# A change to a kernel

A Trainium2 kernel in raw Bass. Each change is traced through the code before it is run; then its result is given, and at the end why.

## The inputs

From the reference program:

~~~python
D_MODEL = 1024
BATCH = 1
SEQ = 1024
DEPTH = 2
DEC_BATCH = 1
DEC_SEQ = 32
PAST_LEN = 512
CHUNK = 64
HEAD_DIM = 64
MIX_WIDTH = D_MODEL
A_WIDTH = MIX_WIDTH // 2
N_HEADS_A = A_WIDTH // HEAD_DIM
N_KV_A = 2
GROUP_A = N_HEADS_A // N_KV_A
KV_WIDTH_A = N_KV_A * HEAD_DIM
WINDOW = 128
WINDOW_CHUNKS = WINDOW // CHUNK
SWA_CACHE = min(WINDOW, PAST_LEN)
ROPE_THETA = 10000.0
R_WIDTH = MIX_WIDTH - A_WIDTH
N_HEADS_R = R_WIDTH // HEAD_DIM
DECAY_LORA = max(32, int(round(1.8 * D_MODEL ** 0.5 / 32)) * 32)
AAA_LORA = max(32, int(round(1.8 * D_MODEL ** 0.5 / 32)) * 32)
GATE_LORA = max(32, int(round(0.6 * D_MODEL ** 0.8 / 32)) * 32)
RWKV_PROJ = 3 * R_WIDTH + DECAY_LORA + AAA_LORA + GATE_LORA
GN_EPS = 6.4e-4
IN_COLS = A_WIDTH + 2 * KV_WIDTH_A + RWKV_PROJ
MEM_LEN = 256
MEM_HEADS = 4
MEM_HEAD_DIM = 128
MEM_WIDTH = MEM_HEADS * MEM_HEAD_DIM
D_FF = -(-8 * D_MODEL // (3 * 256)) * 256
RMS_EPS = 1e-6
NEG_INF = -1e30
N_NORMS = 7
~~~

The reference program's inputs, by name, type and shape:

~~~text
x_prompt: float32 [1, 1024, 1024]
mem_prompt: float32 [1, 256, 1024]
x_sample: float32 [1, 32, 1024]
cache_swa_k: float32 [2, 1, 128, 2, 64]
cache_swa_v: float32 [2, 1, 128, 2, 64]
cache_mem_k: float32 [2, 1, 256, 4, 128]
cache_mem_v: float32 [2, 1, 256, 4, 128]
state_rwkv: float32 [2, 1, 8, 64, 64]
state_shift: float32 [2, 1, 1, 1824]
norm_gains: float32 [2, 7, 1024]
w_in: float32 [2, 1024, 2592]
attn_sink: float32 [2, 8]
shift_mu: float32 [2, 1824]
rwkv_vecs: float32 [2, 6, 512]
rwkv_rk: float32 [2, 8, 64]
rwkv_w2: float32 [2, 64, 512]
rwkv_a2: float32 [2, 64, 512]
rwkv_g2: float32 [2, 160, 512]
w_out: float32 [2, 1024, 1024]
w_mem_q: float32 [2, 1024, 512]
w_mem_kv: float32 [2, 1024, 1024]
w_mem_o: float32 [2, 512, 1024]
w_gate_up: float32 [2, 1024, 5632]
w_down: float32 [2, 2816, 1024]
~~~

## The kernel

This version passes the check below. Parts that the changes do not touch are left out, as marked.

~~~python
from contextlib import ExitStack
import numpy as np
import concourse.bass as bass
from concourse import mybir
F32 = mybir.dt.float32
F32R = mybir.dt.float32r
ALU = mybir.AluOpType
ACT = mybir.ActivationFunctionType
AX = mybir.AxisListType
P = 128
D_MODEL, SEQ, DEC_SEQ, DEPTH, PAST_LEN = 1024, 1024, 32, 2, 512
T = SEQ + DEC_SEQ
CH = 3
CW = T // CH
DB = D_MODEL // P
HEAD, CHUNK, WINDOW = 64, 64, 128
# ... lines 17 to 33 left out
C_ID, C_PERM, C_ONE, C_BD, C_BDM, C_CEN = (i * P for i in range(6))
# ... lines 35 to 38 left out
C_AE = 16 * P
# ... lines 40 to 42 left out
def constants():
# ... lines 44 to 61 left out
    for it in range(4):
        at = C_AE + it * 256
# ... lines 64 to 79 left out
def build(nc, io, ctx):
    def sb(name, shape, dt=F32):
        return ctx.enter_context(nc.sbuf_tensor(name, shape, dt))
    R1 = sb("R1", [P, DB, T])
# ... lines 84 to 87 left out
    WRAW = sb("WRAW", [P, 2, 1024])
    WH, WL = sb("WH", [P, 2, 1024], F32R), sb("WL", [P, 2, 1024], F32R)
    CST = sb("CST", [P, C_COLS])
# ... lines 91 to 95 left out
    AUX = sb("AUX", [P, 1088])
    PS = ctx.enter_context(nc.psum_tensor("PS", [P, 8 * 512], F32))
# ... lines 98 to 102 left out
    def S(name):
        if name.endswith("_psum"):
            name = "product_for_vector" if name in for_vector else "product_for_scalar"
        if name not in sems:
            sems[name] = ctx.enter_context(nc.semaphore(name))
        return sems[name]
    def give(e, *names):
        for name in names:
            e.sem_inc(S(name), 1)
    def bank(b, a=0, z=512):
# ... lines 113 to 123 left out
    def cst(at, w=P):
# ... lines 125 to 133 left out
    SC = r2flat[:, 3 * T:3 * T + 2048].rearrange("p (h k) -> p h k", h=8)
# ... lines 135 to 146 left out
    LTM, XXF = r2flat[:, 3 * T:3 * T + 1536], r2flat[:, 3 * T + 1536:3 * T + 2560]
    T1F = r2flat[:, 3 * T + 2560:3 * T + 3072]
    ATM = AUX[:, 768:1024].rearrange("p (x t) -> p x t", x=2)
    QS = tflat[:, 2560:2816].rearrange("p (x t) -> p x t", x=2)
    w0 = 6 * T
    US = r2flat[:, w0:w0 + 256].rearrange("p (x t) -> p x t", x=2)
    MVS = r2flat[:, w0 + 256:w0 + 512].rearrange("p (x t) -> p x t", x=2)
    ELF = r2flat[:, w0 + 512:w0 + 1536]
# ... lines 155 to 159 left out
    def heads(buf, at, n, tiles):
        return buf[0:n, at:at + 2 * tiles * n].rearrange("p (g t) -> p g t", g=2 * tiles)
    SBD = AUX[:, 0:128]
# ... lines 163 to 168 stand in the diff
    CV = xq[:, 1024:2048].rearrange("p (k d) -> p k d", k=2)
    CKR = xq[:, 2048:3072].rearrange("p (k d) -> p k d", k=2)
# ... lines 171 to 178 left out
    def _(e):
        def weight(slot, src, view=None):
            e.wait_ge(S(f"w_free{slot}"), 1)
            e.sem_inc(S(f"w_free{slot}"), -1)
            dst = WRAW[:, slot, :]
            e.dma_start(view(dst) if view else dst, src).then_inc(S(f"w_full{slot}"), 16)
# ... lines 185 to 190 left out
        with e.Fori(0, DEPTH) as l:
            stream(io["w_mem_kv"], l, 4)
            stream(io["w_in"], l, 2)
            for s in range(2):
                e.wait_ge(S(f"w_free{s}"), 1)
                e.sem_inc(S(f"w_free{s}"), -1)
                for g in range(2):
                    done = "k_part" if g == 0 else f"w_full{s}"
                    e.dma_start(WRAW[:, s, :].rearrange("p (k g n) -> p k g n", k=DB, g=2)[:, :, g, :],
                                w_block(io["w_in"], l, A_WIDTH + s * HEAD, HEAD)).then_inc(S(done), 16)
# ... lines 201 to 237 left out
    def _(e):
# ... lines 239 to 242 left out
        def moved(n=1):
            e.reg_add(due, due, 16 * n)
            e.wait_ge(S("moves"), e.snap(due, min_val=16))
            give(e, "moves_seen")
# ... lines 247 to 266 left out
        with e.Fori(0, DEPTH) as l:
# ... lines 268 to 330 left out
            def level_masks(u):
                _, n, tiles, levels = unit(u)
                mask = lambda at: CST[0:n, at:at + n].unsqueeze(1).broadcast_to([n, 2 * tiles, n])
                lt, xt = heads(LTM, 0, n, tiles), heads(XXF, 512, n, tiles)
                e.wait_ge(S("lt_ready"), 1)
                e.sem_inc(S("lt_ready"), -1)
                for s in range(levels):
                    e.wait_ge(S("elt_free"), 1)
                    e.sem_inc(S("elt_free"), -1)
                    e.tensor_tensor(heads(ELF, (s % 2) * 512, n, tiles), lt, mask(C_LV + s * P), ALU.mult).then_inc(S("elt_ready"), 1)
                    if s == 0:
                        e.tensor_tensor(xt, lt, mask(C_NU), ALU.mult).then_inc(S("pool_done"), 1)
                        e.wait_ge(S("pool_done"), 1)
# ... lines 344 to 367 stand in the diff
                moved()
                give(e, "y_saved")
            e.wait_ge(S("shc_ready"), 1)
            e.sem_inc(S("shc_ready"), -1)
            for g, out in ((0, "new_state_shift_prompt"), (1, "new_state_shift_sample")):
                o = lay(out).rearrange("a b c n -> (a b c) n")
                at = g * 64
                move(o[:, 0:14 * P].rearrange("a (b p) -> (a b) p", p=P), AUX[at:at + 14, 256:384])
                move(o[:, 14 * P:RWKV_PROJ], AUX[at + 14:at + 15, 256:288])
            moved(4)
# ... lines 378 to 404 left out
    def _(e):
        def claim(*banks):
            for b in banks:
                e.wait_ge(S(f"bank{b}"), 1)
                e.sem_inc(S(f"bank{b}"), -1)
        def transposes(items, b, name, base=0):
            claim(b)
            for n, (src, off) in enumerate(items):
                k, m = src.shape
                ins = e.matmul(PS[0:m, b * 512 + off:b * 512 + off + k], src, CST[0:k, C_ID:C_ID + k],
                               is_transpose=True, start=True, stop=True)
            ins.then_inc(S(name), 1)
# ... lines 417 to 452 left out
        with e.Fori(0, DEPTH) as l:
# ... lines 454 to 478 left out
            def att(i, n, slot, parts):
                tok = bass.ds(i, n)
# ... lines 481 to 488 left out
                for hs, h in enumerate(HS):
# ... lines 490 to 492 left out
                    for ks, nk, col in parts:
                        at = 1024 + hs * 256 + col
# ... lines 495 to 534 left out
            def by_token(u):
                t0, n, tiles, _ = unit(u)
                for x in range(tiles):
                    transposes([(R1[:, a, t0 + x * n:t0 + (x + 1) * n], o * P) for o, a in enumerate((0, 2, 3, 4))], x, "tm_psum")
            def scores(u, x):
                t0, n, _, _ = unit(u)
# ... lines 541 to 558 stand in the diff
                e.wait_ge(S("tm_ready"), 1)
                e.sem_inc(S("tm_ready"), -1)
# ... lines 561 to 563 left out
                claim(yb)
                for x in range(tiles):
                    for h in range(2):
                        e.matmul(PS[h * HEAD:(h + 1) * HEAD, yb * 512 + x * n:yb * 512 + (x + 1) * n], bkv(u)[0:n, x, 2, h * HEAD:(h + 1) * HEAD],
                                 heads(LTM, 1024, n, tiles)[:, 2 * x + h, :], start=(x == 0), stop=False, skip_group_check=True)
                claim(3)
                for x in range(tiles):
                    for h in range(2):
                        at = 1536 + x * P + h * HEAD
                        ins = e.matmul(PS[0:n, at:at + HEAD], heads(LTM, 512, n, tiles)[:, 2 * x + h, :], bkv(u)[0:n, x, 2, h * HEAD:(h + 1) * HEAD],
                                       start=True, stop=True)
                ins.then_inc(S("mv_psum"), 1)
            def level_left(u, s):
                _, n, tiles, _ = unit(u)
                e.wait_ge(S("elt_ready"), 1)
# ... lines 579 to 602 stand in the diff
            def solved(u):
                _, n, tiles, _ = unit(u)
# ... lines 605 to 611 stand in the diff
                                       xt[:, 2 * x + h, :], start=True, stop=True)
# ... lines 613 to 619 stand in the diff
                        ins = e.matmul(PS[0:n, at:at + HEAD], xt[:, 2 * x + h, :], MVS[0:n, x, h * HEAD:(h + 1) * HEAD], start=True, stop=True)
                ins.then_inc(S("q_psum"), 1)
            def chunk_u(u, c):
# ... lines 623 to 625 left out
                if c == 0:
                    e.wait_ge(S("pq_ready"), 1)
# ... lines 628 to 634 stand in the diff
            def chunk_state(u, c):
                _, n, _, _ = unit(u)
# ... lines 637 to 643 stand in the diff
                _, n, tiles, _ = unit(u)
                yb = (4, 7)[u % 2]
                for x in range(tiles):
                    for h in range(2):
                        ins = e.matmul(PS[h * HEAD:(h + 1) * HEAD, yb * 512 + x * n:yb * 512 + (x + 1) * n], US[0:n, x, h * HEAD:(h + 1) * HEAD],
                                       heads(tflat, 1536 + (u % 2) * 512, n, tiles)[:, 2 * x + h, :], start=False, stop=True, skip_group_check=True)
                ins.then_inc(S("y_psum"), 1)
            with e.Fori(0, PAIRS) as j:
# ... lines 652 to 663 left out
                for c in range(CH):
                    claim(3 + c)
# ... lines 666 to 669 left out
                for c in range(CH):
                    claim(c)
# ... lines 672 to 674 left out
                for c in range(CH):
                    claim(3 + c)
# ... lines 677 to 682 stand in the diff
                    if u > 0:
                        chunk_u(u - 1, 0)
# ... lines 685 to 693 stand in the diff
                        if u > 0 and s < 3:
# ... lines 695 to 701 left out
                def state_out():
                    e.wait_ge(S("state_ready"), 1)
                    e.sem_inc(S("state_ready"), -1)
                    transposes([(SBD, 0)], 0, "sio_psum")
# ... lines 706 to 716 stand in the diff
                    claim(c)
# ... lines 718 to 720 left out
                for c in range(CH):
                    claim(3 + c)
# ... lines 723 to 725 left out
            claim(0)
# ... lines 727 to 820 left out
    def _(e):
        def copy(dst, src):
            return e.copy(dst, src)
# ... lines 824 to 827 left out
        def evac(slot, dst, m=P, cw=CW, ch=CH, name="dense_psum", b0=None, then=True):
# ... lines 829 to 836 left out
                e.sem_inc(S("act_done"), -1)
# ... lines 838 to 840 left out
        def squares(src, n=T):
# ... lines 842 to 852 left out
                e.sem_inc(S("act_done"), -1)
# ... lines 854 to 869 left out
            e.sem_inc(S("act_done"), -1)
# ... lines 871 to 882 left out
        with e.Fori(0, DEPTH) as l:
# ... lines 884 to 888 left out
            e.sem_inc(S("act_done"), -1)
# ... lines 890 to 904 left out
                e.sem_inc(S("act_done"), -1)
# ... lines 906 to 915 left out
            def raw(m=P):
                def dst(c):
# ... lines 918 to 931 left out
            e.sem_inc(S("act_done"), -1)
            e.activation(SG1, SG1, ACT.Sigmoid).then_inc(S("act_done"), 1)
            e.wait_ge(S("act_done"), 1)
            e.sem_inc(S("act_done"), -1)
            e.activation(SG2[0:32, :], SG2[0:32, :], ACT.Sigmoid).then_inc(S("act_done"), 1)
            e.wait_ge(S("act_done"), 1)
            e.sem_inc(S("act_done"), -1)
            def att(i, n, slot, width, kts):
# ... lines 940 to 944 left out
                e.sem_inc(S("act_done"), -1)
# ... lines 946 to 952 left out
                for g in range(4):
# ... lines 954 to 956 left out
                    for kt, nk in enumerate(kts):
                        src = bank(b).rearrange("p (h k q) -> p h k q", h=2, k=2)
# ... lines 959 to 961 left out
                    e.sem_inc(S("act_done"), -1)
# ... lines 963 to 968 left out
                copy(OT[:, :, 0:n], PS[:, 1024:1024 + 4 * n].rearrange("p (a t) -> p a t", a=4)).then_inc(S("act_done"), 1)
                e.wait_ge(S("act_done"), 1)
                e.sem_inc(S("act_done"), -1)
                give(e, "bank2", "ot_ready")
            def keys_out(n):
                e.wait_ge(S("ko_psum"), 1)
                e.sem_inc(S("ko_psum"), -1)
                copy(KO[0:n, :], PS[0:n, 0:P]).then_inc(S("act_done"), 1)
                e.wait_ge(S("act_done"), 1)
                e.sem_inc(S("act_done"), -1)
# ... lines 979 to 984 left out
            for v in range(2):
                e.wait_ge(S("kc_psum"), 1)
                e.sem_inc(S("kc_psum"), -1)
                copy(KR[:, v, 1, :], PS[:, v * 512:v * 512 + P]).then_inc(S("act_done"), 1)
                e.wait_ge(S("act_done"), 1)
                e.sem_inc(S("act_done"), -1)
# ... lines 991 to 997 left out
            def by_token(u):
                _, n, tiles, _ = unit(u)
                for x in range(tiles):
                    e.wait_ge(S("tm_psum"), 1)
                    e.sem_inc(S("tm_psum"), -1)
                    copy(ATM[0:n, x, :], PS[0:n, x * 512:x * 512 + P])
                    copy(bkv(u)[0:n, x, :, :], PS[0:n, x * 512 + P:(x + 1) * 512].rearrange("p (a t) -> p a t", a=3)).then_inc(S("act_done"), 1)
                    e.wait_ge(S("act_done"), 1)
                    e.sem_inc(S("act_done"), -1)
# ... lines 1007 to 1010 left out
                copy(MVS[0:n, 0:tiles, :], PS[0:n, 1536:1536 + tiles * P].rearrange("p (x t) -> p x t", x=tiles)).then_inc(S("act_done"), 1)
                e.wait_ge(S("act_done"), 1)
                e.sem_inc(S("act_done"), -1)
                give(e, "bank3", "mv_ready")
# ... lines 1015 to 1026 stand in the diff
                e.sem_inc(S("pts_psum"), -1)
                copy(PTS[:, 0:tiles, 0:n], PS[:, 1024:1024 + tiles * n].rearrange("p (x t) -> p x t", x=tiles)).then_inc(S("act_done"), 1)
                e.wait_ge(S("act_done"), 1)
                e.sem_inc(S("act_done"), -1)
                give(e, "bank2")
                e.wait_ge(S("q_psum"), 1)
                e.sem_inc(S("q_psum"), -1)
                copy(QS[0:n, 0:tiles, :], PS[0:n, 1536:1536 + tiles * P].rearrange("p (x t) -> p x t", x=tiles)).then_inc(S("act_done"), 1)
                e.wait_ge(S("act_done"), 1)
                e.sem_inc(S("act_done"), -1)
                give(e, "bank3", "pq_ready", "q_ready")
            def outputs(u):
# ... lines 1039 to 1042 left out
                copy(YY[:, t0:t0 + tiles * n], PS[:, yb * 512:yb * 512 + tiles * n]).then_inc(S("act_done"), 1)
                e.wait_ge(S("act_done"), 1)
                e.sem_inc(S("act_done"), -1)
                give(e, f"bank{yb}")
            with e.Fori(0, PAIRS) as j:
# ... lines 1048 to 1059 left out
                    e.sem_inc(S("act_done"), -1)
# ... lines 1061 to 1066 left out
                    e.sem_inc(S("act_done"), -1)
                    give(e, f"bank{c}")
                for c in range(CH):
                    e.wait_ge(S("z_psum"), 1)
                    e.sem_inc(S("z_psum"), -1)
                    copy(GG[:, chunk(c)], bank(3 + c, 0, CW)).then_inc(S("act_done"), 1)
                    e.wait_ge(S("act_done"), 1)
                    e.sem_inc(S("act_done"), -1)
# ... lines 1075 to 1084 left out
                e.sem_inc(S("act_done"), -1)
# ... lines 1086 to 1092 left out
                for u in range(UNITS + 1):
                    by_token(u)
                    levels_left(u)
# ... lines 1096 to 1113 stand in the diff
                    e.sem_inc(S("yc_psum"), -1)
                    copy(TMP[:, 1, chunk(c)], bank(c, 0, CW)).then_inc(S("act_done"), 1)
                    e.wait_ge(S("act_done"), 1)
                    e.sem_inc(S("act_done"), -1)
# ... lines 1118 to 1120 left out
                e.sem_inc(S("act_done"), -1)
# ... lines 1122 to 1127 left out
                    e.sem_inc(S("act_done"), -1)
# ... lines 1129 to 1136 left out
            e.sem_inc(S("act_done"), -1)
# ... lines 1138 to 1141 left out
            for b in range(DB):
                copy(HH[:, b, :], R2[:, b, :]).then_inc(S("hh_ready"), 1)
# ... lines 1144 to 1158 left out
            def mem_keys():
                for kt in range(2):
                    e.wait_ge(S("ckt_psum"), 1)
                    e.sem_inc(S("ckt_psum"), -1)
                    copy(CKT[:, :, kt * P:(kt + 1) * P], bank(6 + kt).rearrange("p (h k) -> p h k", h=4)).then_inc(S("act_done"), 1)
                    e.wait_ge(S("act_done"), 1)
                    e.sem_inc(S("act_done"), -1)
# ... lines 1166 to 1176 left out
                e.sem_inc(S("act_done"), -1)
# ... lines 1178 to 1183 left out
                    e.sem_inc(S("act_done"), -1)
# ... lines 1185 to 1212 left out
                        e.sem_inc(S("act_done"), -1)
# ... lines 1214 to 1237 left out
                e.sem_inc(S("act_done"), -1)
# ... lines 1239 to 1245 left out
    def _(e):
# ... lines 1247 to 1249 left out
            e.tensor_tensor(WL[:, slot, :], WRAW[:, slot, :], WH[:, slot, :].bitcast(F32), ALU.subtract).then_inc(S("dve_done"), 1)
            e.wait_ge(S("dve_done"), 1)
            e.sem_inc(S("dve_done"), -1)
# ... lines 1253 to 1260 left out
            e.tensor_tensor(TMP[:, 2, 0:n], TMP[:, 0, 0:n], TMP[:, 1, 0:n], ALU.add).then_inc(S("dve_done"), 1)
            e.wait_ge(S("dve_done"), 1)
            e.sem_inc(S("dve_done"), -1)
# ... lines 1264 to 1267 left out
                e.tensor_tensor(TMP[:, 2, 0:n], TMP[:, 2, 0:n], TMP[:, b % 2, 0:n], ALU.add).then_inc(S("dve_done"), 1)
                e.wait_ge(S("dve_done"), 1)
                e.sem_inc(S("dve_done"), -1)
# ... lines 1271 to 1276 left out
            e.sem_inc(S("dve_done"), -1)
        def scaled(dst, src, gain, n):
            return e.scalar_tensor_tensor(out=dst, in0=src, scalar=PRM[:, gain:gain + 1], in1=TMP[:, 0, 0:n], op0=ALU.mult, op1=ALU.mult)
        def normed(src, which, n=T):
# ... lines 1281 to 1284 left out
            e.sem_inc(S("dve_done"), -1)
# ... lines 1286 to 1290 left out
                    e.sem_inc(S("dve_done"), -1)
# ... lines 1292 to 1294 left out
                e.tensor_tensor(HL[:, b, 0:n], t(b), HH[:, b, 0:n].bitcast(F32), ALU.subtract).then_inc(S("dve_done"), 1)
                e.wait_ge(S("dve_done"), 1)
                e.sem_inc(S("dve_done"), -1)
# ... lines 1298 to 1303 left out
                e.sem_inc(S("dve_done"), -1)
                e.tensor_tensor(R1[:, b, :], R1[:, b, :], TMP[:, 1 + b % 2, :], ALU.add).then_inc(S("dve_done"), 1)
                e.wait_ge(S("dve_done"), 1)
                e.sem_inc(S("dve_done"), -1)
# ... lines 1308 to 1313 left out
        e.sem_inc(S("dve_done"), -1)
# ... lines 1315 to 1317 left out
            e.tensor_copy(dst, PS[:, 512:1024].rearrange("p (b t) -> p b t", b=4)[:, :, 0:n]).then_inc(S("dve_done"), 1)
            e.wait_ge(S("dve_done"), 1)
            e.sem_inc(S("dve_done"), -1)
# ... lines 1321 to 1335 left out
        with e.Fori(0, DEPTH) as l:
            e.memset(TMP[:, 0, 0:P], 0.0).then_inc(S("dve_done"), 1)
            e.wait_ge(S("dve_done"), 1)
            e.sem_inc(S("dve_done"), -1)
# ... lines 1340 to 1356 left out
                e.sem_inc(S("dve_done"), -1)
                e.tensor_copy(PRAW[0:m, SEQ + 1:SEQ + 2], sh).then_inc(S("dve_done"), 1)
                e.wait_ge(S("dve_done"), 1)
                e.sem_inc(S("dve_done"), -1)
                e.wait_ge(S("praw_ready"), 1)
                e.sem_inc(S("praw_ready"), -1)
                e.tensor_tensor(dst[:, 0:SEQ], PRAW[0:m, 0:SEQ], PRAW[0:m, 1:SEQ + 1], ALU.subtract).then_inc(S("dve_done"), 1)
                e.wait_ge(S("dve_done"), 1)
                e.sem_inc(S("dve_done"), -1)
                e.tensor_tensor(dst[:, SEQ:T], PRAW[0:m, SEQ + 1:T + 1], PRAW[0:m, SEQ + 2:T + 2], ALU.subtract).then_inc(S("dve_done"), 1)
                e.wait_ge(S("dve_done"), 1)
                e.sem_inc(S("dve_done"), -1)
                e.scalar_tensor_tensor(out=dst[:, 0:SEQ], in0=dst[:, 0:SEQ], scalar=mu, in1=PRAW[0:m, 1:SEQ + 1], op0=ALU.mult, op1=ALU.add).then_inc(S("dve_done"), 1)
                e.wait_ge(S("dve_done"), 1)
                e.sem_inc(S("dve_done"), -1)
                e.scalar_tensor_tensor(out=dst[:, SEQ:T], in0=dst[:, SEQ:T], scalar=mu, in1=PRAW[0:m, SEQ + 2:T + 2], op0=ALU.mult, op1=ALU.add).then_inc(S("dve_done"), 1)
                e.wait_ge(S("dve_done"), 1)
                e.sem_inc(S("dve_done"), -1)
            def kept(at, m=P):
                for g, col in ((0, SEQ), (16, T + 1)):
                    e.tensor_copy(at(g), PRAW[0:m, col:col + 1]).then_inc(S("dve_done"), 1)
                    e.wait_ge(S("dve_done"), 1)
                    e.sem_inc(S("dve_done"), -1)
# ... lines 1380 to 1390 left out
            e.sem_inc(S("dve_done"), -1)
            e.memset(VT[:, 1, :], 0.0).then_inc(S("dve_done"), 1)
            e.wait_ge(S("dve_done"), 1)
            e.sem_inc(S("dve_done"), -1)
            def att(i, n, slot, width, mask):
                tok = bass.ds(i, n)
                cs, sn = (x[:, tok].unsqueeze(1).broadcast_to([P, 6, n]) for x in (COS, SIN))
                e.tensor_tensor(RT[:, :, 0:n], R1[:, 0:6, tok], cs, ALU.mult).then_inc(S("dve_done"), 1)
                e.wait_ge(S("dve_done"), 1)
                e.sem_inc(S("dve_done"), -1)
                e.wait_ge(S("swap_psum"), 1)
                e.sem_inc(S("swap_psum"), -1)
                e.tensor_tensor(RU[:, 0:4, 0:n], PS[:, 0:4 * n].rearrange("p (a t) -> p a t", a=4), sn[:, 0:4, :], ALU.mult).then_inc(S("dve_done"), 1)
                e.wait_ge(S("dve_done"), 1)
                e.sem_inc(S("dve_done"), -1)
                e.tensor_tensor(RU[:, 4:6, 0:n], PS[:, 512:512 + 2 * n].rearrange("p (a t) -> p a t", a=2), sn[:, 0:2, :], ALU.mult).then_inc(S("dve_done"), 1)
                e.wait_ge(S("dve_done"), 1)
                e.sem_inc(S("dve_done"), -1)
                give(e, "bank0", "bank1")
                e.tensor_tensor(QR[:, :, 0:n], RT[:, 0:4, 0:n], RU[:, 0:4, 0:n], ALU.add).then_inc(S("dve_done"), 1)
                e.wait_ge(S("dve_done"), 1)
                e.sem_inc(S("dve_done"), -1)
                e.tensor_tensor(KR[:, :, slot, 0:n], RT[:, 4:6, 0:n], RU[:, 4:6, 0:n], ALU.add).then_inc(S("dve_done"), 1)
                e.wait_ge(S("dve_done"), 1)
                e.sem_inc(S("dve_done"), -1)
# ... lines 1416 to 1420 left out
                for g in range(4):
                    e.wait_ge(S("score_psum"), 1)
                    e.sem_inc(S("score_psum"), -1)
                    src = PS[0:n, 1024 + g * 512:1536 + g * 512].rearrange("p (h k) -> p h k", h=2)[:, :, 0:width]
                    dst = SC[0:n, 2 * g:2 * g + 2, 0:width]
                    if mask is None:
                        e.tensor_scalar(dst, src, HEAD ** -0.5, None, ALU.mult).then_inc(S("dve_done"), 1)
                        e.wait_ge(S("dve_done"), 1)
                        e.sem_inc(S("dve_done"), -1)
                        give(e, f"bank{2 + g}")
                    else:
                        e.scalar_tensor_tensor(out=dst, in0=src, scalar=HEAD ** -0.5, in1=mask.unsqueeze(1).broadcast_to([n, 2, width]),
                                                    op0=ALU.mult, op1=ALU.add).then_inc(S("dve_done"), 1)
                        e.wait_ge(S("dve_done"), 1)
                        e.sem_inc(S("dve_done"), -1)
                        give(e, f"bank{2 + g}")
                e.tensor_reduce(ST[0:n, 0:8], s, AX.X, ALU.max).then_inc(S("dve_done"), 1)
# ... lines 1438 to 1442 left out
                e.tensor_scalar(ST[0:n, 16:24], ST[0:n, 8:16], -1.0, None, ALU.mult).then_inc(S("dve_done"), 1)
                e.wait_ge(S("dve_done"), 1)
                e.sem_inc(S("dve_done"), -1)
                e.tensor_tensor(ST[0:n, 32:40], ST[0:n, 40:48], ST[0:n, 8:16], ALU.subtract).then_inc(S("dve_done"), 1)
# ... lines 1447 to 1451 left out
                e.tensor_tensor(ST[0:n, 0:8], ST[0:n, 24:32], ST[0:n, 32:40], ALU.add).then_inc(S("dve_done"), 1)
# ... lines 1453 to 1457 left out
                e.tensor_tensor(s, s, ST[0:n, 0:8].unsqueeze(2).broadcast_to([n, 8, width]), ALU.mult).then_inc(S("dve_done"), 1)
# ... lines 1459 to 1472 left out
            def scores(u, x):
# ... lines 1474 to 1480 stand in the diff
                                m3.unsqueeze(1).broadcast_to([n, 2, 3, n]), ALU.mult)
                e.tensor_tensor(heads(tflat, 1536 + (u % 2) * 512, n, tiles)[:, 2 * x:2 * x + 2, :], src[:, :, 3 * n:4 * n],
# ... lines 1483 to 1489 stand in the diff
                _, n, tiles, _ = unit(u)
# ... lines 1491 to 1507 stand in the diff
                for k in range(0 if s < levels - 1 else 1, 2):
# ... lines 1509 to 1518 stand in the diff
                if c == 0:
                    e.wait_ge(S("q_ready"), 1)
# ... lines 1521 to 1530 stand in the diff
                e.sem_inc(S("dve_done"), -1)
            def chunk_state(u, c):
                ec = 20 + 4 * u + c
                e.wait_ge(S("ds_psum"), 1)
                e.sem_inc(S("ds_psum"), -1)
                for h in range(2):
# ... lines 1537 to 1547 stand in the diff
                e.tensor_copy(PC[:, 0:3], PRM[:, bass.ds(MU_AT + j, 9)][:, 0:9:4]).then_inc(S("dve_done"), 1)
                e.wait_ge(S("dve_done"), 1)
# ... lines 1550 to 1559 left out
                e.tensor_scalar(PC[:, 13:14], PC[:, 6:7], -1.0, 1.0, ALU.mult, ALU.add).then_inc(S("dve_done"), 1)
# ... lines 1561 to 1563 left out
                for b, dst in enumerate((RR, KF, VV)):
# ... lines 1565 to 1570 stand in the diff
                        e.wait_ge(S("dve_done"), 1)
# ... lines 1572 to 1584 left out
                e.tensor_tensor_scan(DD, SEG, DD2, 0.0, ALU.mult, ALU.add).then_inc(S("dve_done"), 1)
# ... lines 1586 to 1594 left out
                e.tensor_tensor(EC[:, 0:16], d[:, :, 63], ST[:, 0:16], ALU.subtract).then_inc(S("dve_done"), 1)
                e.wait_ge(S("dve_done"), 1)
                e.sem_inc(S("dve_done"), -1)
                e.tensor_tensor(EC[:, 0:15], EC[:, 0:15], ST[:, 1:16], ALU.add).then_inc(S("dve_done"), 1)
                e.wait_ge(S("dve_done"), 1)
                e.sem_inc(S("dve_done"), -1)
                e.tensor_tensor(EC[:, 16:17], DD[:, T - 1:T], ST[:, 16:17], ALU.subtract).then_inc(S("dve_done"), 1)
# ... lines 1602 to 1606 left out
                e.tensor_tensor(d, d, ST[:, 0:16].unsqueeze(2).broadcast_to([P, 16, CHUNK]), ALU.subtract).then_inc(S("dve_done"), 1)
                e.wait_ge(S("dve_done"), 1)
                e.sem_inc(S("dve_done"), -1)
                e.tensor_scalar(DD[:, SEQ:T], DD[:, SEQ:T], ST[:, 16:17], None, ALU.subtract).then_inc(S("dve_done"), 1)
                e.wait_ge(S("dve_done"), 1)
                e.sem_inc(S("dve_done"), -1)
                e.tensor_tensor(DD2, DD, DD2, ALU.subtract).then_inc(S("dve_done"), 1)
                e.wait_ge(S("dve_done"), 1)
                e.sem_inc(S("dve_done"), -1)
                e.tensor_scalar(KK, KF, PC[:, 5:6], None, ALU.mult).then_inc(S("dve_done"), 1)
# ... lines 1617 to 1619 left out
                e.tensor_scalar(TMP[:, 1, :], BB, PC[:, 6:7], PC[:, 13:14], ALU.mult, ALU.add).then_inc(S("dve_done"), 1)
                e.wait_ge(S("dve_done"), 1)
                e.sem_inc(S("dve_done"), -1)
                e.tensor_tensor(KF, KF, TMP[:, 1, :], ALU.mult).then_inc(S("dve_done"), 1)
                e.wait_ge(S("dve_done"), 1)
                e.sem_inc(S("dve_done"), -1)
                e.scalar_tensor_tensor(out=TMP[:, 1, :], in0=RR, scalar=PC[:, 12:13], in1=KF, op0=ALU.mult, op1=ALU.mult).then_inc(S("dve_done"), 1)
# ... lines 1627 to 1637 left out
                for c in range(CH):
                    e.wait_ge(S("rk_psum"), 1)
                    e.sem_inc(S("rk_psum"), -1)
                    e.tensor_tensor(BON[:, chunk(c)], VV[:, chunk(c)], bank(3 + c, 0, CW), ALU.mult).then_inc(S("dve_done"), 1)
# ... lines 1642 to 1649 left out
                e.tensor_tensor(KK, KK, TMP[:, 2, :], ALU.mult).then_inc(S("dve_done"), 1)
                e.wait_ge(S("dve_done"), 1)
                e.sem_inc(S("dve_done"), -1)
                e.tensor_tensor(BB, BB, KK, ALU.mult).then_inc(S("dve_done"), 1)
# ... lines 1654 to 1658 left out
                e.tensor_tensor(RR, RR, TMP[:, 0, :], ALU.mult).then_inc(S("dve_done"), 1)
                e.wait_ge(S("dve_done"), 1)
                e.sem_inc(S("dve_done"), -1)
                e.tensor_tensor(KK, KK, TMP[:, 1, :], ALU.mult).then_inc(S("dve_done"), 1)
                e.wait_ge(S("dve_done"), 1)
                e.sem_inc(S("dve_done"), -1)
                e.tensor_tensor(BB, BB, TMP[:, 2, :], ALU.mult).then_inc(S("dve_done"), 1)
                e.wait_ge(S("dve_done"), 1)
                e.sem_inc(S("dve_done"), -1)
# ... lines 1668 to 1673 stand in the diff
                give(e, "state_ready", "til_ready")
                for u in range(UNITS + 1):
                    _, _, tiles, levels = unit(u)
                    if u > 0:
                        chunk_u(u - 1, 0)
# ... lines 1679 to 1687 stand in the diff
                        level_right(u, s)
                        if u > 0 and s < 3:
                            chunk_state(u - 1, s + 1)
                e.wait_ge(S("sin_psum"), 1)
                e.sem_inc(S("sin_psum"), -1)
                e.tensor_scalar(SBD, PS[:, 512:512 + P], EC[:, 37:38], None, ALU.mult).then_inc(S("dve_done"), 1)
                e.wait_ge(S("dve_done"), 1)
                e.sem_inc(S("dve_done"), -1)
                give(e, "bank1", "state_ready")
# ... lines 1697 to 1703 left out
                e.tensor_tensor(YY, TMP[:, 1, :], TMP[:, 2, :], ALU.mult).then_inc(S("dve_done"), 1)
                e.wait_ge(S("dve_done"), 1)
                e.sem_inc(S("dve_done"), -1)
                e.tensor_scalar(YY, YY, PC[:, 7:8], PC[:, 8:9], ALU.mult, ALU.add).then_inc(S("dve_done"), 1)
                e.wait_ge(S("dve_done"), 1)
                e.sem_inc(S("dve_done"), -1)
                e.tensor_tensor(YY, YY, BON, ALU.add).then_inc(S("dve_done"), 1)
                e.wait_ge(S("dve_done"), 1)
                e.sem_inc(S("dve_done"), -1)
                e.tensor_tensor(YY, YY, GG, ALU.mult).then_inc(S("dve_done"), 1)
                e.wait_ge(S("dve_done"), 1)
                e.sem_inc(S("dve_done"), -1)
# ... lines 1716 to 1721 stand in the diff
            e.sem_inc(S("mix_dve"), -1)
            for b in range(DB):
                e.wait_ge(S("hh_ready"), 1)
                e.sem_inc(S("hh_ready"), -1)
                e.tensor_tensor(HL[:, b, :], R2[:, b, :], HH[:, b, :].bitcast(F32), ALU.subtract).then_inc(S("dve_done"), 1)
# ... lines 1727 to 1736 left out
            def cross(i, n):
# ... lines 1738 to 1742 left out
                e.tensor_scalar(ST[0:n, 4:8], ST[0:n, 0:4], -float(P) ** -0.5, None, ALU.mult).then_inc(S("dve_done"), 1)
# ... lines 1744 to 1751 left out
                e.tensor_tensor(CP[0:n, :, :], CP[0:n, :, :], ST[0:n, 0:4].unsqueeze(2).broadcast_to([n, 4, MEM]), ALU.mult).then_inc(S("dve_done"), 1)
# ... lines 1753 to 1757 left out
                e.tensor_tensor(HL[:, 0:4, bass.ds(i, n)], PS[:, 2048:2048 + 4 * n].rearrange("p (h q) -> p h q", h=4),
                                     HH[:, 0:4, bass.ds(i, n)].bitcast(F32), ALU.subtract).then_inc(S("dve_done"), 1)
# ... lines 1760 to 1837 left out
~~~

## The check

Each version is built for the chip and then run in the instruction-level simulator with its race detector on. The run must end, and the outputs must be finite and agree with the reference within bounds. A version can fail by a data race, a semaphore race, a deadlock, NaN or inf, wrong values, a read of memory that it has not written, or a refusal by the build. The simulator fills memory that was never written with NaN and refuses most reads of bytes that still belong to an earlier tile.

## Change 1, to the kernel above

~~~diff
--- before.py
+++ after.py
@@ -163,6 +163,7 @@
     STMP = AUX[:, 128:256]
     SIO = AUX[:, 256:384]
     LW = AUX[:, 384:768]
+    SAMPLE_IN, SAMPLE_OUT = AUX[:, 384:512], AUX[:, 512:640]
     SHC = AUX[:, 1024:1056]
     xq = r2flat[:, 4 * T:8 * T]
     CKT = xq[:, 0:1024].rearrange("p (h k) -> p h k", h=4)
@@ -344,24 +345,27 @@
                         e.sem_inc(S("pool_done"), -1)
                         e.tensor_tensor(xt, xt, mask(C_ID), ALU.add).then_inc(S("xt_ready"), 1)
             with e.Fori(0, PAIRS) as j:
-                def states(name, store):
+                def states(name, buf, store):
                     dram = lay(name).rearrange("a b h v k -> (a b h v) k")
                     for h in range(2):
                         d = dram[bass.ds(j * P + h * HEAD, HEAD), :]
-                        t = SIO[h * HEAD:(h + 1) * HEAD, h * HEAD:(h + 1) * HEAD]
+                        t = buf[h * HEAD:(h + 1) * HEAD, h * HEAD:(h + 1) * HEAD]
                         move(d if store else t, t if store else d)
-                    moved(2)
+                e.wait_ge(S("sin_free"), 1)
+                e.sem_inc(S("sin_free"), -1)
+                states("state_rwkv", SAMPLE_IN, False)
+                moved(2)
+                give(e, "state_in")
                 for u in range(UNITS + 1):
                     level_masks(u)
                 e.wait_ge(S("state_out"), 1)
                 e.sem_inc(S("state_out"), -1)
-                states("new_state_rwkv_prompt", True)
-                states("state_rwkv", False)
-                give(e, "state_in")
+                states("new_state_rwkv_prompt", SIO, True)
                 e.wait_ge(S("state_out"), 1)
                 e.sem_inc(S("state_out"), -1)
-                states("new_state_rwkv_sample", True)
-                give(e, "state_saved")
+                states("new_state_rwkv_sample", SAMPLE_OUT, True)
+                moved(4)
+                give(e, "states_saved")
                 e.wait_ge(S("y_ready"), 1)
                 e.sem_inc(S("y_ready"), -1)
                 move(mix_dram[:, bass.ds(j + 4, 1), :].rearrange("p a t -> p (a t)"), YY)
@@ -541,18 +545,20 @@
                 tok = slice(t0 + x * n, t0 + (x + 1) * n)
                 for h in range(2):
                     p = slice(h * HEAD, (h + 1) * HEAD)
-                    claim(2 + h)
-                    out = PS[0:n, (2 + h) * 512:(2 + h) * 512 + 4 * n].rearrange("p (a t) -> p a t", a=4)
+                    b = 2 + h - 2 * x
+                    claim(b)
+                    out = PS[0:n, b * 512:b * 512 + 4 * n].rearrange("p (a t) -> p a t", a=4)
                     e.matmul(out[:, 0:4:3, :], R1[p, 2, tok], R1[p, 0:2, tok], start=True, stop=True)
                     e.matmul(out[:, 1:3, :], R1[p, 3, tok], R1[p, 0:2, tok], start=True, stop=True).then_inc(S("sm_psum"), 1)
             def low(u):
                 t0, n, tiles, _ = unit(u)
                 for h in range(2):
                     p = slice(h * HEAD, (h + 1) * HEAD)
-                    claim(h)
+                    claim(2 + h)
                     for x in range(tiles):
                         tok = slice(t0 + x * n, t0 + (x + 1) * n)
-                        ins = e.matmul(PS[0:n, h * 512 + x * n:h * 512 + (x + 1) * n], R1[p, 0, tok], R1[p, 2, tok], start=True, stop=True)
+                        at = (2 + h) * 512 + x * n
+                        ins = e.matmul(PS[0:n, at:at + n], R1[p, 0, tok], R1[p, 2, tok], start=True, stop=True)
                     ins.then_inc(S("l_psum"), 1)
             def value_parts(u):
                 _, n, tiles, _ = unit(u)
@@ -579,24 +585,31 @@
                 e.sem_inc(S("elt_ready"), -1)
                 e.wait_ge(S("x_ready"), 1)
                 e.sem_inc(S("x_ready"), -1)
-                claim(2)
-                for g in range(2 * tiles):
-                    ins = e.matmul(PS[0:n, 1024 + g * n:1024 + (g + 1) * n], heads(ELF, (s % 2) * 512, n, tiles)[:, g, :],
-                                   heads(XXF, 0, n, tiles)[:, g, :], start=True, stop=True)
-                ins.then_inc(S("t1_psum"), 1)
+                for x in range(tiles):
+                    if s == 0:
+                        claim(2 + x)
+                    for h in range(2):
+                        g, at = 2 * x + h, (2 + x) * 512 + h * n
+                        ins = e.matmul(PS[0:n, at:at + n], heads(ELF, (s % 2) * 512, n, tiles)[:, g, :],
+                                       heads(XXF, 0, n, tiles)[:, g, :], start=True, stop=True)
+                    ins.then_inc(S("t1_psum"), 1)
             def level_right(u, s):
                 _, n, tiles, levels = unit(u)
                 xt, t1 = heads(XXF, 512, n, tiles), heads(T1F, 0, n, tiles)
-                e.wait_ge(S("t1_ready"), 1)
-                e.sem_inc(S("t1_ready"), -1)
                 e.wait_ge(S("xt_ready"), 1)
                 e.sem_inc(S("xt_ready"), -1)
+                if s == 0:
+                    claim(0, 1)
                 if s < levels - 1:
-                    claim(0)
-                    for g in range(2 * tiles):
-                        ins = e.matmul(PS[0:n, g * n:(g + 1) * n], xt[:, g, :], t1[:, g, :], start=True, stop=True)
+                    for x in range(tiles):
+                        e.wait_ge(S("t1_ready"), 1)
+                        e.sem_inc(S("t1_ready"), -1)
+                        for g in (2 * x, 2 * x + 1):
+                            ins = e.matmul(PS[0:n, g * n:(g + 1) * n], xt[:, g, :], t1[:, g, :], start=True, stop=True)
                     ins.then_inc(S("dx_psum"), 1)
-                claim(1)
+                else:
+                    e.wait_ge(S("t1_ready"), tiles)
+                    e.sem_inc(S("t1_ready"), -tiles)
                 for g in range(2 * tiles):
                     ins = e.matmul(PS[0:n, 512 + g * n:512 + (g + 1) * n], t1[:, g, :], xt[:, g, :], start=True, stop=True)
                 ins.then_inc(S("dx_psum"), 1)
@@ -605,7 +618,7 @@
                 xt = heads(XXF, 512, n, tiles)
                 e.wait_ge(S("xt_ready"), 1)
                 e.sem_inc(S("xt_ready"), -1)
-                claim(2)
+                give(e, "bank0", "bank1")
                 for x in range(tiles):
                     for h in range(2):
                         ins = e.matmul(PS[h * HEAD:(h + 1) * HEAD, 1024 + x * n:1024 + (x + 1) * n], ATM[0:n, x, h * HEAD:(h + 1) * HEAD],
@@ -613,7 +626,8 @@
                 ins.then_inc(S("pts_psum"), 1)
                 e.wait_ge(S("mv_ready"), 1)
                 e.sem_inc(S("mv_ready"), -1)
-                claim(3)
+                if tiles == 1:
+                    claim(3)
                 for x in range(tiles):
                     for h in range(2):
                         at = 1536 + x * P + h * HEAD
@@ -628,7 +642,6 @@
                     e.sem_inc(S("pq_ready"), -1)
                 e.wait_ge(S("state_ready"), 1)
                 e.sem_inc(S("state_ready"), -1)
-                claim(6)
                 e.matmul(PS[a:a + cn, 3072:3072 + P], PTS[:, x, a:a + cn], SBD, start=True, stop=True).then_inc(S("u_psum"), 1)
                 e.matmul(PS[:, yb * 512 + c * CHUNK:yb * 512 + c * CHUNK + cn], SBD, RR[:, t0 + c * CHUNK:t0 + c * CHUNK + cn],
                          start=False, stop=False, skip_group_check=True)
@@ -637,7 +650,6 @@
                 r, x = slice((c % 2) * CHUNK, (c % 2) * CHUNK + min(n, CHUNK)), c // 2
                 e.wait_ge(S("u_ready"), 1)
                 e.sem_inc(S("u_ready"), -1)
-                claim(5)
                 e.matmul(PS[:, 2560:2560 + P], bkv(u)[r, x, 1, :], bkv(u)[r, x, 2, :], start=True, stop=False)
                 e.matmul(PS[:, 2560:2560 + P], bkv(u)[r, x, 0, :], US[r, x, :], start=False, stop=True).then_inc(S("ds_psum"), 1)
             def outputs(u):
@@ -677,6 +689,7 @@
                     e.matmul(bank(3 + c, 0, CW), cst(C_BD), TMP[:, 1, chunk(c)], start=True, stop=True).then_inc(S("rk_psum"), 1)
                 e.wait_ge(S("til_ready"), 1)
                 e.sem_inc(S("til_ready"), -1)
+                claim(5, 6)
                 for u in range(UNITS + 1):
                     _, _, tiles, levels = unit(u)
                     by_token(u)
@@ -685,9 +698,9 @@
                     scores(u, 0)
                     if u > 0:
                         chunk_state(u - 1, 0)
-                    low(u)
                     if tiles == 2:
                         scores(u, 1)
+                    low(u)
                     value_parts(u)
                     for s in range(levels):
                         level_left(u, s)
@@ -706,11 +719,12 @@
                 state_out()
                 e.wait_ge(S("state_in"), 1)
                 e.sem_inc(S("state_in"), -1)
-                transposes([(SIO, 0)], 1, "sin_psum")
+                transposes([(SAMPLE_IN, 0)], 1, "sin_psum")
                 chunk_u(UNITS, 0)
                 chunk_state(UNITS, 0)
                 outputs(UNITS)
                 state_out()
+                give(e, "bank5", "bank6")
                 e.wait_ge(S("yy_ready"), 1)
                 e.sem_inc(S("yy_ready"), -1)
                 for c in range(CH):
@@ -1015,12 +1029,13 @@
             def levels_left(u):
                 _, n, tiles, levels = unit(u)
                 for s in range(levels):
-                    e.wait_ge(S("t1_psum"), 1)
-                    e.sem_inc(S("t1_psum"), -1)
-                    copy(T1F[0:n, 0:2 * tiles * n], PS[0:n, 1024:1024 + 2 * tiles * n]).then_inc(S("act_done"), 1)
-                    e.wait_ge(S("act_done"), 1)
-                    e.sem_inc(S("act_done"), -1)
-                    give(e, "bank2", "t1_ready", "elt_free")
+                    for x in range(tiles):
+                        e.wait_ge(S("t1_psum"), 1)
+                        e.sem_inc(S("t1_psum"), -1)
+                        if x == tiles - 1:
+                            give(e, "elt_free")
+                        w = slice(2 * x * n, 2 * (x + 1) * n)
+                        copy(T1F[0:n, w], PS[0:n, (2 + x) * 512:(2 + x) * 512 + 2 * n]).then_inc(S("t1_ready"), 1)
             def solved(u):
                 _, n, tiles, _ = unit(u)
                 e.wait_ge(S("pts_psum"), 1)
@@ -1096,18 +1111,16 @@
                     if u > 0:
                         outputs(u - 1)
                     solved(u)
-                def state_out():
+                def state_out(dst):
                     e.wait_ge(S("sio_psum"), 1)
                     e.sem_inc(S("sio_psum"), -1)
-                    copy(SIO, PS[:, 0:P]).then_inc(S("act_done"), 1)
+                    copy(dst, PS[:, 0:P]).then_inc(S("act_done"), 1)
                     e.wait_ge(S("act_done"), 1)
                     e.sem_inc(S("act_done"), -1)
                     give(e, "bank0", "state_out")
-                state_out()
+                state_out(SIO)
                 outputs(UNITS)
-                state_out()
-                e.wait_ge(S("state_saved"), 1)
-                e.sem_inc(S("state_saved"), -1)
+                state_out(SAMPLE_OUT)
                 give(e, "yy_ready")
                 for c in range(CH):
                     e.wait_ge(S("yc_psum"), 1)
@@ -1474,7 +1487,7 @@
                 _, n, tiles, _ = unit(u)
                 e.wait_ge(S("sm_psum"), 2)
                 e.sem_inc(S("sm_psum"), -2)
-                src = PS[0:n, 1024:2048].rearrange("p (h c) -> p h c", h=2)
+                src = PS[0:n, 1024 * (1 - x):1024 * (2 - x)].rearrange("p (h c) -> p h c", h=2)
                 dst = LTM[0:n, :].rearrange("p (a c) -> p a c", a=3)[:, :, 0:2 * tiles * n].rearrange("p a (g t) -> p g a t", t=n)
                 m3 = CST[0:n, C_M3:C_M3 + 3 * P].rearrange("p (a t) -> p a t", a=3)[:, :, 0:n]
                 e.tensor_tensor(dst[:, 2 * x:2 * x + 2, :, :], src[:, :, 0:3 * n].rearrange("p h (a t) -> p h a t", a=3),
@@ -1483,7 +1496,7 @@
                                      m3[:, 2, :].unsqueeze(1).broadcast_to([n, 2, n]), ALU.mult).then_inc(S("dve_done"), 1)
                 e.wait_ge(S("dve_done"), 1)
                 e.sem_inc(S("dve_done"), -1)
-                give(e, "bank2", "bank3")
+                give(e, f"bank{2 - 2 * x}", f"bank{3 - 2 * x}")
                 if x == tiles - 1:
                     give(e, "lt_ready", "sm_ready")
             def low(u):
@@ -1491,17 +1504,14 @@
                 e.wait_ge(S("l_psum"), 2)
                 e.sem_inc(S("l_psum"), -2)
                 mask = lambda at: CST[0:n, at:at + n].unsqueeze(1).broadcast_to([n, 2 * tiles, n])
-                src = PS[0:n, 0:1024].rearrange("p (h c) -> p h c", h=2)[:, :, 0:tiles * n].rearrange("p h (x t) -> p x h t", x=tiles)
+                src = PS[0:n, 1024:2048].rearrange("p (h c) -> p h c", h=2)[:, :, 0:tiles * n].rearrange("p h (x t) -> p x h t", x=tiles)
                 dst = heads(XXF, 0, n, tiles)
                 e.tensor_tensor(dst.rearrange("p (x h) t -> p x h t", h=2), src,
                                      mask(C_NL).rearrange("p (x h) t -> p x h t", h=2), ALU.mult).then_inc(S("dve_done"), 1)
                 e.wait_ge(S("dve_done"), 1)
                 e.sem_inc(S("dve_done"), -1)
-                give(e, "bank0", "bank1")
-                e.tensor_tensor(dst, dst, mask(C_ID), ALU.add).then_inc(S("dve_done"), 1)
-                e.wait_ge(S("dve_done"), 1)
-                e.sem_inc(S("dve_done"), -1)
-                give(e, "x_ready")
+                give(e, "bank2", "bank3")
+                e.tensor_tensor(dst, dst, mask(C_ID), ALU.add).then_inc(S("x_ready"), 1)
             def level_right(u, s):
                 _, n, tiles, levels = unit(u)
                 w = 2 * tiles * n
@@ -1509,10 +1519,7 @@
                     xx = XXF[0:n, k * 512:k * 512 + w]
                     e.wait_ge(S("dx_psum"), 1)
                     e.sem_inc(S("dx_psum"), -1)
-                    e.tensor_tensor(xx, xx, PS[0:n, k * 512:k * 512 + w], ALU.subtract).then_inc(S("dve_done"), 1)
-                    e.wait_ge(S("dve_done"), 1)
-                    e.sem_inc(S("dve_done"), -1)
-                    give(e, f"bank{k}", "x_ready" if k == 0 else "xt_ready")
+                    e.tensor_tensor(xx, xx, PS[0:n, k * 512:k * 512 + w], ALU.subtract).then_inc(S(("x_ready", "xt_ready")[k]), 1)
             def chunk_u(u, c):
                 _, n, _, _ = unit(u)
                 r, x = slice((c % 2) * CHUNK, (c % 2) * CHUNK + min(n, CHUNK)), c // 2
@@ -1521,10 +1528,8 @@
                     e.sem_inc(S("q_ready"), -1)
                 e.wait_ge(S("u_psum"), 1)
                 e.sem_inc(S("u_psum"), -1)
-                e.scalar_tensor_tensor(out=US[r, x, :], in0=PS[r, 3072:3072 + P], scalar=-1.0, in1=QS[r, x, :], op0=ALU.mult, op1=ALU.subtract).then_inc(S("dve_done"), 1)
-                e.wait_ge(S("dve_done"), 1)
-                e.sem_inc(S("dve_done"), -1)
-                give(e, "bank6", "u_ready")
+                e.scalar_tensor_tensor(out=US[r, x, :], in0=PS[r, 3072:3072 + P], scalar=-1.0, in1=QS[r, x, :],
+                                       op0=ALU.mult, op1=ALU.subtract).then_inc(S("u_ready"), 1)
                 ec = 20 + 4 * u + c
                 e.tensor_scalar(STMP, SBD, EC[:, ec:ec + 1], None, ALU.mult).then_inc(S("dve_done"), 1)
                 e.wait_ge(S("dve_done"), 1)
@@ -1537,11 +1542,8 @@
                     p, q = slice(h * HEAD, (h + 1) * HEAD), 2560 + h * HEAD
                     ins = e.scalar_tensor_tensor(out=SBD[p, h * HEAD:(h + 1) * HEAD], in0=PS[p, q:q + HEAD], scalar=EC[p, ec:ec + 1],
                                                  in1=STMP[p, h * HEAD:(h + 1) * HEAD], op0=ALU.mult, op1=ALU.add)
-                ins.then_inc(S("dve_done"), 1)
-                e.wait_ge(S("dve_done"), 1)
-                e.sem_inc(S("dve_done"), -1)
-                give(e, "bank5", "state_ready")
-            give(e, "y_saved")
+                ins.then_inc(S("state_ready"), 1)
+            give(e, "y_saved", "states_saved")
             with e.Fori(0, PAIRS) as j:
                 e.wait_ge(S("y_saved"), 1)
                 e.sem_inc(S("y_saved"), -1)
@@ -1565,6 +1567,8 @@
                     shifted(dst, PC[:, b:b + 1], PC[:, 9 + b:10 + b])
                     kept(lambda g: SHC[:, bass.ds(j + (b * 4 + g), 1)])
                     if b == 1:
+                        e.wait_ge(S("states_saved"), 1)
+                        e.sem_inc(S("states_saved"), -1)
                         e.wait_ge(S("wh_ready1"), 1)
                         e.sem_inc(S("wh_ready1"), -1)
                         e.tensor_copy(LW, WRAW[:, 1, 0:3 * P]).then_inc(S("dve_done"), 1)
@@ -1668,6 +1672,10 @@
                 e.tensor_tensor(KF, KF, TMP[:, 2, :], ALU.mult).then_inc(S("dve_done"), 1)
                 e.wait_ge(S("dve_done"), 1)
                 e.sem_inc(S("dve_done"), -1)
+                e.memset(SAMPLE_IN, 0.0).then_inc(S("dve_done"), 1)
+                e.wait_ge(S("dve_done"), 1)
+                e.sem_inc(S("dve_done"), -1)
+                give(e, "sin_free")
                 e.memset(SBD, 0.0).then_inc(S("dve_done"), 1)
                 e.wait_ge(S("dve_done"), 1)
                 e.sem_inc(S("dve_done"), -1)
@@ -1679,9 +1687,9 @@
                     scores(u, 0)
                     if u > 0:
                         chunk_state(u - 1, 0)
-                    low(u)
                     if tiles == 2:
                         scores(u, 1)
+                    low(u)
                     for s in range(levels):
                         if u > 0 and s < 3:
                             chunk_u(u - 1, s + 1)
@@ -1716,6 +1724,8 @@
                 give(e, "y_ready")
             e.wait_ge(S("y_saved"), 1)
             e.sem_inc(S("y_saved"), -1)
+            e.wait_ge(S("states_saved"), 1)
+            e.sem_inc(S("states_saved"), -1)
             give(e, "shc_full")
             barrier(e, "dve")
             e.wait_ge(S("mix_dve"), 1)
~~~

### Trace

1. The hunks, in order.
- `SAMPLE_IN` = AUX 384:512 and `SAMPLE_OUT` = AUX 512:640, both inside `LW` (384:768).
- GpSimd: the sample load moves ahead of `level_masks` behind `sin_free`; both stores end in one `moved(4)` and `states_saved`.
- TensorE `scores`: bank `2+h-2x`. `low`: banks 2, 3.
- TensorE `level_left`: bank 2+x, claimed at s=0 only. `level_right`: banks 0, 1 claimed at s=0; `t1_ready` counted per tile.
- TensorE `solved`: gives `bank0`, `bank1`; `claim(2)` removed; `claim(3)` only for one tile.
- `claim(6)` and `claim(5)` become one `claim(5, 6)` per pair, given back after the last `state_out`; `low` follows `scores(u, 1)`.
- ScalarE: `levels_left` per tile with no `act_done` wait and no bank give; `state_out(dst)`; the `state_saved` wait removed.
- VectorE: new bank numbers; `x_ready`, `xt_ready`, `u_ready`, `state_ready` attached to the instructions; a `states_saved` token; memset of `SAMPLE_IN`.

2. Bank tokens, two-tile unit. `by_token` takes 0, 1; the ScalarE give line is left out. `scores(u,0)` takes 2, 3 and VectorE gives `bank2`, `bank3` from `src` 1024:2048. `scores(u,1)` takes 0, 1, `src` is 0:1024, VectorE gives `bank0`, `bank1`. `low` takes 2, 3 and VectorE gives them. `value_parts` takes 3; ScalarE gives `"bank3", "mv_ready"`. `level_left` s=0 takes 2, 3, `level_right` s=0 takes 0, 1. TensorE `solved` gives 0, 1; ScalarE `solved` gives 2, then 3. For one tile, `level_left` takes 2 only and `solved` claims 3. Every token returns.

3. Counts. `t1_psum`: tiles per level on both sides. `t1_ready`: tiles given per level; taken one at a time, or `tiles` at once on the last level. `elt_free`: one per level. `x_ready`: 1 from `low` plus levels−1 against levels waits. `sin_free`, `state_in`: one per pair. `states_saved`: 1 plus PAIRS given, PAIRS plus 1 taken. Can GpSimd's new first wait hang? `sin_free` is given before `til_ready` and needs from GpSimd only the previous pair's tokens, so no cycle forms.

4. Bank 2+x without a claim at s≥1. ScalarE's copy of level s increments `t1_ready`; TensorE waits for both tiles in `level_right(s)` before it issues `level_left(s+1)`. The same wait at the last level covers the unclaimed writes to banks 2 and 3 in `solved`. With x=1 TensorE writes bank 3 while ScalarE reads bank 2: different banks. `elt_free` follows the last `t1_psum` wait, which is attached to the last matmul reading `ELF`; matmuls complete in program order (the Trainium skill, "PSUM — Partial Sum Buffer"). These accesses are ordered.

5. `T1F` rewritten at level s+1. Its readers are the `level_right(s)` matmuls, which precede the matmul carrying `t1_psum` of s+1. ScalarE waits on that semaphore, which closes it.

6. Banks 0, 1 at s≥1. Bank 0's VectorE read carries `x_ready`, taken in `level_left(s+1)`. Bank 1's carries `xt_ready`, taken at the head of `level_right(s+1)`. The final `xt_ready` precedes `give(e, "bank0", "bank1")`; bank 0's last read, at levels−2, was awaited through `x_ready`. VectorE's own rewrite of `xx` follows `dx_psum`, downstream of both waits. Sound.

7. Can `x_ready` or `xt_ready` hold two increments? `xt_ready` from GpSimd is taken in `level_right(u,0)` before the `dx_psum` that releases VectorE's first one. The next unit's needs `lt_ready`, which comes after TensorE's `solved(u)`. `x_ready` from `low(u+1)` needs `l_psum`, later still. At most one is outstanding.

8. `sm_psum`, now `scores(u,1)` uses other banks. Before the change, `claim(2)` in `scores(u,1)` held TensorE until VectorE had run `sem_inc(S("sm_psum"), -2)`. Now it claims banks 0, 1, which come from ScalarE's `by_token`. For u≥1 TensorE runs `chunk_state(u-1, 0)` between the two calls. It waits `u_ready`, from VectorE's `chunk_u(u-1, 0)`, which VectorE issues before its own `scores(u,0)`. That wait therefore does not pass through the decrement. For u=0 nothing stands between the calls at all.

9. Values for u=0, taking it as a two-tile unit (`unit` is left out; `ec = 20 + 4*u + c` gives four 64-token chunks, two tiles of 128). TensorE raises `sm_psum` to 1, 2 in `scores(0,0)`, then 3, 4 in `scores(0,1)`. VectorE waits ≥2 and subtracts 2. The third and fourth increments have no order against that wait or that decrement: the wait may see 2, 3 or 4. Does the data suffer? All four increments come from matmuls finishing in program order, so ≥2 always means banks 2, 3 are written, and the second wait always means banks 0, 1 are. The data is safe; the increments remain unordered with the wait and the decrement.

10. Is the pattern already in the passing code? In VectorE's `att`, `score_psum` is awaited once per g with banks 2+g, and `tm_psum` once per x with banks x. A TensorE producer there can run ahead of the decrement in the same way; the TensorE side of `att` is left out, but `by_token` is printed and claims independent banks 0, 1. One in-order producer and one consumer give each wait a single meaning by cumulative count. `sm_psum`, `t1_psum` and `t1_ready` have that form. How a detector classifies it, the Trainium skill does not say.

11. Banks 5, 6 without claims. The bank 6 read carries `u_ready`; TensorE takes it in `chunk_state` before the next `chunk_u`. The bank 5 reads end in `state_ready`, taken in the next `chunk_u` or `state_out`. At the prompt's end `state_out` takes the last `state_ready`, and the `sin_psum` path gives a fresh one. `give(e, "bank5", "bank6")` follows the wait inside the final `state_out`. VectorE reads `SBD` in `chunk_u` after `u_psum`, downstream of `state_ready`. `STMP` keeps its `dve_done` wait. No gap appears.

12. `SAMPLE_IN` over `LW`. The memset fills all 128×128, so the off-diagonal blocks the transpose reads are written; the DMA follows `sin_free`, the transpose follows `state_in`. The `LW` readers are left out; VectorE consumes `rk_psum`, whose matmuls stand last before `til_ready` on TensorE, ahead of the memset, so earlier matmuls are complete. The next pair's `tensor_copy(LW, ...)` waits `states_saved`, after `moved(4)`, after ScalarE's second `state_out`, which follows the `SAMPLE_IN` transpose in matmul order.

13. `state_out` and `SIO`. The prompt store is issued without `moved`, but `SIO` is rewritten only in the next pair, behind `states_saved`. Both `state_out` gives come from ScalarE in order, so GpSimd's two waits keep their meaning, although the second give is no longer ordered after the first decrement. With `state_saved` gone, `yy_ready` releases work on `TMP`, `YY` and banks, none of it in AUX 256:640 among the printed lines. The `SHC` staging into AUX 256:384 follows the final `states_saved` wait before `shc_full`.

14. Weighing. No data access was found unordered, counts balance, and operands and space are unchanged in kind. The possible fault is a semaphore race on `sm_psum` or `state_out`, where one producer now runs ahead; cumulative order keeps each wait unambiguous. The riskiest new access is the `LW` refill over `SAMPLE_OUT` during its store, closed by `e.wait_ge(S("states_saved"), 1)`. The version should pass.

Verdict before the run: it passes the check (chance of passing: 66 in 100).

### Result

The version passed the check.

## Why change 1 passed

A near version failed with a data race:

~~~text
PsumBankConflict: PSUM bank conflict (core 0): Activation READ(PS) and the earlier PE WRITE(PS) both use PSUM bank 2, partitions 0-31, and nothing orders them: the earlier instruction is PE instruction #1688 and engine Activation is only synchronized with PE instructions through #1686.
Prior Instruction I-2485 :  PE Matmult out=[dt.float32@PS_set+1408:[[4096, 128], [1, 128]]] in=[dt.float32@R2_set+5088:[[8448, 128], [1, 128]], dt.float32@R2_set+7232:[[8448, 128], [1, 128]]] start_tensor_calc=True stop_tensor_calc=True tile_size=(128, 128) tile_position=(0, 0)  update:S[product_for_scalar]++1
[cut]
~~~

From that version to this one:

~~~diff
--- before.py
+++ after.py
@@ -586,9 +586,10 @@
                 e.wait_ge(S("x_ready"), 1)
                 e.sem_inc(S("x_ready"), -1)
-                if s == 0:
-                    claim(2)
                 for x in range(tiles):
-                    for g in (2 * x, 2 * x + 1):
-                        ins = e.matmul(PS[0:n, 1024 + g * n:1024 + (g + 1) * n], heads(ELF, (s % 2) * 512, n, tiles)[:, g, :],
+                    if s == 0:
+                        claim(2 + x)
+                    for h in range(2):
+                        g, at = 2 * x + h, (2 + x) * 512 + h * n
+                        ins = e.matmul(PS[0:n, at:at + n], heads(ELF, (s % 2) * 512, n, tiles)[:, g, :],
                                        heads(XXF, 0, n, tiles)[:, g, :], start=True, stop=True)
                     ins.then_inc(S("t1_psum"), 1)
@@ -626,5 +627,6 @@
                 e.wait_ge(S("mv_ready"), 1)
                 e.sem_inc(S("mv_ready"), -1)
-                claim(3)
+                if tiles == 1:
+                    claim(3)
                 for x in range(tiles):
                     for h in range(2):
@@ -1034,5 +1036,5 @@
                             give(e, "elt_free")
                         w = slice(2 * x * n, 2 * (x + 1) * n)
-                        copy(T1F[0:n, w], PS[0:n, 1024 + w.start:1024 + w.stop]).then_inc(S("t1_ready"), 1)
+                        copy(T1F[0:n, w], PS[0:n, (2 + x) * 512:(2 + x) * 512 + 2 * n]).then_inc(S("t1_ready"), 1)
             def solved(u):
                 _, n, tiles, _ = unit(u)
~~~

The weak spot is ScalarE's `levels_left`, which now copies per tile after one `t1_psum` wait while TensorE goes on to the next tile. The Trainium skill, "PSUM — Partial Sum Buffer", states that two engines on one bank and quadrant collide even at different columns, so guarding goes by bank.

This version keeps them apart with `g, at = 2 * x + h, (2 + x) * 512 + h * n`: tile 0 writes bank 2, tile 1 writes bank 3, and ScalarE reads `(2 + x) * 512`. Reuse at the next level is ordered by the `t1_ready` waits in `level_right`.

The near version wrote every `g` at `1024 + g * n`, all in bank 2. The message names a write at 1408 = 1024 + 3·128, so g = 3, the last matmul of tile 1, carrying the `product_for_scalar` increment. ScalarE was synchronized only through #1686, two instructions before #1688; the read is likely the tile 0 copy, columns 1024 to 1280, disjoint from the write but in the same bank. Before the change, one increment after all `2 * tiles` matmuls covered the whole bank. Since `level_left` now holds bank 3 for two tiles, `solved` claims it only `if tiles == 1`; a second claim would hang (not run).

On a chip. No chip run of this version is shown, and a pass in the simulator leaves that open.

The trace in hindsight. The forecast was right. Step 4 decided it: tile 1 is written to bank 3 while ScalarE reads bank 2. Step 14 named the `LW` refill as riskiest; the near run points to `level_left`. Step 10 misplaces one wait: `tm_psum` is awaited in ScalarE's `by_token`, not in VectorE's `att`. The result settles steps 8 to 10 and 13 for the checker: increments from an in-order producer, left unordered with the decrement, raised no semaphore race in this run. Steps 3 and 8 to 10 missed that `S` maps every `_psum` name onto two shared semaphores, so per-name values were a simplification. Steps 2, 9 and 10 rested on left-out lines; step 12 guessed that the `LW` readers are TensorE matmuls.

To carry over. When one PSUM hand-off is split into per-tile increments so that the reader starts early, check that the producer's later matmuls target a different bank or quadrant from the part being read, since disjoint columns do not suffice. Then recount the claims for each bank newly held.
